# A change to a kernel

A Trainium2 kernel in Tile. Each change is traced through the code before it is run; then its result is given, and at the end why.

## The inputs

From the reference program:

~~~python
D_MODEL = 1024
BATCH = 1
SEQ = 512
DEPTH = 2
HEAD_DIM = 64
A_HEADS = 6
A_PATTERNS = ((128, 1), (512, 4), (2048, 16))
B_HEADS = 5
B_QK_DIM = 32
B_V_DIM = 64
C_HEADS = 5
C_Q_RANK = 192
C_KV_RANK = 128
C_NOPE_DIM = 64
C_ROPE_DIM = 32
C_V_DIM = 64
C_ROPE_THETA = 10000.0
ROPE_THETA = 500000.0
ROPE_FRACTION = 4
IN_COLS = (A_HEADS * HEAD_DIM, A_HEADS * HEAD_DIM, A_HEADS * HEAD_DIM,
           B_HEADS * 2 * B_QK_DIM, B_HEADS * 2 * B_QK_DIM, B_HEADS * B_V_DIM,
           C_Q_RANK, C_KV_RANK, C_ROPE_DIM)
IN_WIDTH = sum(IN_COLS)
MIX_WIDTH = A_HEADS * HEAD_DIM + B_HEADS * B_V_DIM + C_HEADS * C_V_DIM
N_EXPERTS = 16
CAPACITY_FACTOR = 2
EXPERT_FF = 1408
Q_BLOCK = 128
NORM_EPS = 1e-6
SUBLN_EPS = 1e-5
NEG_INF = -1e30
kernel_name = 'hybrid_dilated_diff_mla_ec_encoder'
_drawn_inputs = setup_inputs
def setup_inputs(seed: int = 0) -> dict:
    key = jax.random.key(seed)
    ks = jax.random.split(key, 24)
    f32 = jnp.float32
    def nrm(k, shape, fan_in):
        return jax.random.normal(k, shape, f32) * (fan_in ** -0.5)
    def gain(k, shape):
        return 1.0 + 0.02 * jax.random.normal(k, shape, f32)
    x = jax.random.normal(ks[0], (BATCH, SEQ, D_MODEL), f32)
    offsets = jax.random.randint(ks[1], (BATCH, 1), 0, 1024)
    positions = (jnp.arange(SEQ, dtype=jnp.int32)[None, :] + offsets).astype(jnp.int32)
    return {
        'x': x,
        'positions': positions,
        'attn_norm_g': gain(ks[2], (DEPTH, D_MODEL)),
        'w_in': nrm(ks[3], (DEPTH, D_MODEL, IN_WIDTH), D_MODEL),
        'lam_q1': 0.1 * jax.random.normal(ks[4], (DEPTH, B_QK_DIM), f32),
        'lam_k1': 0.1 * jax.random.normal(ks[5], (DEPTH, B_QK_DIM), f32),
        'lam_q2': 0.1 * jax.random.normal(ks[6], (DEPTH, B_QK_DIM), f32),
        'lam_k2': 0.1 * jax.random.normal(ks[7], (DEPTH, B_QK_DIM), f32),
        'diff_subln_g': gain(ks[8], (DEPTH, B_V_DIM)),
        'mla_q_norm_g': gain(ks[9], (DEPTH, C_Q_RANK)),
        'mla_w_uq': nrm(ks[10], (DEPTH, C_Q_RANK, C_HEADS * (C_NOPE_DIM + C_ROPE_DIM)), C_Q_RANK),
        'mla_kv_norm_g': gain(ks[11], (DEPTH, C_KV_RANK)),
        'mla_w_ukv': nrm(ks[12], (DEPTH, C_KV_RANK, C_HEADS * (C_NOPE_DIM + C_V_DIM)), C_KV_RANK),
        'dil_out_g': gain(ks[13], (DEPTH, A_HEADS * HEAD_DIM)),
        'mla_out_g': gain(ks[14], (DEPTH, C_HEADS * C_V_DIM)),
        'w_out': nrm(ks[15], (DEPTH, MIX_WIDTH, D_MODEL), MIX_WIDTH),
        'ffn_norm_g': gain(ks[16], (DEPTH, D_MODEL)),
        'w_router': nrm(ks[17], (DEPTH, D_MODEL, N_EXPERTS), D_MODEL),
        'w_gate': nrm(ks[18], (DEPTH, N_EXPERTS, D_MODEL, EXPERT_FF), D_MODEL),
        'w_up': nrm(ks[19], (DEPTH, N_EXPERTS, D_MODEL, EXPERT_FF), D_MODEL),
        'w_down': nrm(ks[20], (DEPTH, N_EXPERTS, EXPERT_FF, D_MODEL), EXPERT_FF),
        'final_norm_g': gain(ks[21], (D_MODEL,)),
    }
def setup_inputs(seed=0):
    import zlib
    import numpy as np
    out = dict(_drawn_inputs(seed))
    spreads = {}
    factors = {'lam_q1': 2.934,
     'lam_q2': 7.34,
     'lam_k2': 3.576,
     'diff_subln_g': 4.299,
     'mla_q_norm_g': 4.434,
     'mla_kv_norm_g': 2.698,
     'dil_out_g': 3.372,
     'mla_out_g': 3.927,
     'ffn_norm_g': 3.528,
     'final_norm_g': 2.776}
    for name, (base, spread) in spreads.items():
        noise = np.random.default_rng([zlib.crc32(name.encode()), seed]).standard_normal(out[name].shape)
        drawn = base * np.exp(spread * noise) if base else spread * noise
        out[name] = __import__('jax').numpy.asarray(drawn.astype(out[name].dtype))
    for name, factor in factors.items():
        out[name] = (out[name] * factor).astype(out[name].dtype)
    return out
~~~

## The kernel

This version passes the check below. Parts that the changes do not touch are left out, as marked.

~~~python
import math
from contextlib import ExitStack
import numpy as np
import concourse.bass as bass
import concourse.tile as tile
from concourse import mybir
from concourse.masks import make_identity
from concourse._compat import with_exitstack
F32 = mybir.dt.float32
F32R = mybir.dt.float32r
I32 = mybir.dt.int32
U32 = mybir.dt.uint32
AF = mybir.ActivationFunctionType
ALU = mybir.AluOpType
AX = mybir.AxisListType
PSUM = bass.MemoryType.PSUM
DRAM = bass.MemoryType.DRAM
P = 128
S = 512
D = 1024
L = 2
NT = S // P
KD = D // P
E = 16
FF = 1408
NJ = FF // P
CAP = 64
SLOT = 3072
RING = 3
EXTRA = 12
SEQ = "xxxxx0xxxx21hxxx"
TLAG = 2
W_AT = [59, 60, 62, 63, 64, 65, 67, 68]
FILL = {n: 2 for n in range(70, 80)}
SPAN = 2 * FF
LAG = 4
FIRST = 256
PB = 9
RB = 24
SA = 64 ** -0.5
SB = 32 ** -0.5
SC = 96 ** -0.5
BIG = 1.0e30
TWO_PI = 6.283185
INV_A = [1.0, 0.193922758102417, 0.03760603070259094, 0.00729266507551074, 0.001414213445968926,
         0.00027424818836152554, 5.3182957344688475e-05, 1.0313385246263351e-05]
INV_B = [1.0, 0.03760603070259094, 0.001414213445968926, 5.3182957344688475e-05]
INV_C = [1.0, 0.5623413324356079, 0.3162277638912201, 0.17782793939113617, 0.10000000149011612,
# ... lines 49 to 51 left out
SHUF_A = [i ^ 8 if i < 16 else i for i in range(32)]
SHUF_B = [i ^ 4 if i < 8 else i for i in range(32)]
SHUF_C = [i ^ 16 for i in range(32)]
PG_Q, PG_KV, PG_MIX, PG_LAM, PG_WR, PG_FFN, PG_N = 0, 2, 3, 11, 139, 267, 275
CN_INV, CN_MIXS, CN_MIXE, CN_BS, CN_REST, CN_N = 0, 1, 17, 81, 86, 89
ORDER = [6, 11, 7, 12, 8, 13, 9, 14, 10, 15, 0, 1, 2, 3, 4, 5]
def twelve_bits(v, n):
    out, rest = [], v
    for _ in range(n):
        m, e = math.frexp(rest)
        piece = math.ldexp(math.floor(m * 4096.0), e - 12)
        out.append(piece)
        rest -= piece
    return out
@with_exitstack
def body(ctx, tc, x_in, pos, w_in, w_uq, w_ukv, w_out, w_gate, w_up, w_down, gatt, gfin, params, consts, band, sel, out):
    nc = tc.nc
    cp = ctx.enter_context(tc.tile_pool(name="cp", bufs=1))
    ring = ctx.enter_context(tc.tile_pool(name="ring", bufs=1, reuse_waits="tile"))
    pp = ctx.enter_context(tc.tile_pool(name="pp", bufs=8, space=PSUM))
    dp = ctx.enter_context(tc.tile_pool(name="dp", bufs=1, space=DRAM))
    uid = [0]
    def nm(s):
        uid[0] += 1
        return f"{s}_{uid[0]}"
    def bank():
        return pp.tile([P, 512], F32, tag="ps", name=nm("ps"))
    state = {"extra": None}
    def slot(tag):
        return ring.tile([P, SLOT], F32, tag=tag, name=nm("slot"))
    def load(src, a, b):
        s = state["extra"]()
        v = s[:, : a * b].rearrange("p (a b) -> p a b", a=a)
        ins = nc.sync.dma_start(v, src)
        tc.keep_in_program_order(ins)
        return v
    cn = cp.tile([P, CN_N], F32, name="cn")
    x = cp.tile([P, NT, D], F32, name="x")
    gcol = cp.tile([P, L, KD], F32, name="gcol")
# ... lines 91 to 93 left out
    mhalf = cp.tile([P, 8], F32, name="mhalf")
    nc.vector.memset(mhalf, -0.5)
    ident = cp.tile([P, P], F32, name="ident")
    make_identity(nc, ident)
    ones = cp.tile([P, 1], F32, name="ones")
    nc.vector.memset(ones, 1.0)
    iota = cp.tile([P, P], F32, name="iota")
    tab_d = dp.tile([6, P, S], F32, name="tab_d")
    xs_d = [dp.tile([S, D], F32, name=f"xs_d{l}") for l in range(L)]
    bst_d = [dp.tile([P, 20, S], F32, name=f"bst_d{l}") for l in range(L)]
    ast_d = [dp.tile([6, P, 3, S], F32, name=f"ast_d{l}") for l in range(L)]
    def power(pool, v, n):
        r = pool.tile([P, 8], F32, tag="rr", bufs=RB, name=nm("r"))[:, :n]
        nc.gpsimd.tensor_tensor(r, v, mhalf[:, :n], op=ALU.pow)
        return r
    def row_rstd(pool, ss, n, eps):
        v = pool.tile([P, 8], F32, tag="rr", bufs=RB, name=nm("v"))[:, :1]
        nc.vector.tensor_scalar(v, ss, 1.0 / n, eps, op0=ALU.mult, op1=ALU.add)
        return power(pool, v, 1)
    def make_angles(pool):
        iota_i = pool.tile([P, S], I32, tag="P", bufs=PB, name="iota_i")[:, :P]
        nc.gpsimd.iota(iota_i, pattern=[[1, P]], base=0, channel_multiplier=0)
        nc.gpsimd.tensor_copy(iota, iota_i)
        sl = pool.tile([P, 6 * P], F32, tag="pt", bufs=4, name="sl")
        nc.sync.dma_start(sl, sel)
        w = [pool.tile([P, S], F32, tag="P", bufs=PB, name=f"tabw{i}").rearrange("p (a b) -> p a b", a=4) for i in range(2)]
# ... lines 120 to 124 left out
        V = nc.vector
        def frac(t):
            yield V.tensor_copy(ni, t)
            yield V.tensor_copy(nf, ni)
            yield V.tensor_sub(t, t, nf)
        def wrap(t):
            yield V.tensor_scalar(nf, t, 0.5, None, op0=ALU.is_gt)
            yield V.tensor_sub(t, t, nf)
            yield V.tensor_scalar(nf, t, -0.5, None, op0=ALU.is_lt)
            yield V.tensor_add(t, t, nf)
# ... lines 135 to 155 left out
        def sines():
            got = []
            for src, tag in ((f, "w0"), (u, "w1")):
                wide = pool.tile([P, S], F32, tag=tag, name=f"wide_{tag}")
                nc.gpsimd.memset(wide, 0.0)
                for t in range(NT):
                    q = slice(32 * t, 32 * t + 32)
                    nc.scalar.activation(wide[q, t * P : (t + 1) * P], src[q], AF.Sin, scale=TWO_PI)
                got.append(wide)
            return sl, got[0], got[1]
        return steps(), sines
    def make_tables(tabs, sl, cs, sn):
        for i in range(6):
            pt = bank()
            nc.tensor.matmul(pt, sl[:, i * P : (i + 1) * P], cs if i % 2 == 0 else sn, start=True, stop=True)
            q = slice(0, P) if i < 4 else slice(64, 96)
            if i % 2 == 0:
                nc.vector.tensor_scalar(tabs[i][q], pt[q], cn[q, CN_REST + i // 2 : CN_REST + i // 2 + 1], None, op0=ALU.add)
            else:
                nc.vector.tensor_copy(tabs[i][q], pt[q])
            nc.scalar.dma_start(tab_d[i, q], tabs[i][q])
    def attention(l, ap, wk, op):
        lam_init = 0.8 - 0.6 * math.exp(-0.3 * l)
        tab_c = ap.tile([P, 2, S], F32, name="tab_c")
        pg = ap.tile([P, PG_N], F32, name="pg")
        bandt = ap.tile([P, 896], F32, name="bandt")
        uq0 = ap.tile([P, 480], F32, name="uq0")
        uq1 = tab_c[0:64, 1, :480]
        ukv = ap.tile([P, 5, P], F32, name="ukv")
        rb = wk.tile([P, S], F32, tag="P", bufs=PB, name="rb")
        xh = op.tile([P, KD, S], F32R, tag="big", name="xh")
        xl = [wk.tile([P, 4, S], F32R, tag="st", bufs=4, name=nm("xl")) for _ in range(2)]
        def pump(n):
            for _ in range(n):
                next(steps, None)
# ... lines 191 to 203 left out
        def fetch():
            if len(loaded) < len(plan):
                c0, n, _ = plan[len(loaded)]
                v = slot(f"s{(len(loaded) + 2) % RING}")[:, : KD * n].rearrange("p (k f) -> p k f", k=KD)
                cuts = (0, 128, n) if not loaded else (0, n)
                for a, b in zip(cuts, cuts[1:]):
                    nc.sync.dma_start(v[:, :, a:b], w_in[l, :, c0 + a : c0 + b].rearrange("(k p) f -> p k f", p=P))
                loaded.append(v)
# ... lines 212 to 222 left out
        def weigh(i):
            if i < len(chunks):
                gi, cols, ks = chunks[i]
                for a, m in cols:
                    v = loaded[gi][:, ks[0] : ks[-1] + 1, a : a + m]
                    g = gcol[:, l, ks[0] : ks[-1] + 1].unsqueeze(2).to_broadcast([P, len(ks), m])
                    tc.keep_in_program_order(nc.gpsimd.tensor_tensor(v, v, g, op=ALU.mult))
        def split(i):
# ... lines 231 to 234 left out
            w = wk.tile([P, 2 * KD * P], F32R, tag="pt", bufs=4, name=nm("w"))[:, : 2 * len(ks) * n].rearrange("p (c k f) -> p c k f", c=2, k=len(ks))
# ... lines 236 to 243 left out
        def turn_x(t):
            for h in range(2):
                pt = bank()
                for k in range(4):
                    nc.tensor.transpose(pt[:, k * P : (k + 1) * P], x[:, t, (h * 4 + k) * P : (h * 4 + k + 1) * P], ident)
                pv = pt.rearrange("p (k s) -> p k s", k=4)
                hv = xh[:, h * 4 : h * 4 + 4, t * P : (t + 1) * P]
                nc.scalar.copy(hv, pv)
                nc.vector.tensor_tensor(xl[h][:, :, t * P : (t + 1) * P], pv, hv.bitcast(F32), op=ALU.subtract)
        def row_norms():
            ss = wk.tile([P, 8], F32, tag="rr", bufs=RB, name=nm("ss"))[:, :NT]
            for t in range(NT):
                junk = wk.tile([P, D], F32, tag="pt", bufs=4, name=nm("junk"))
                nc.scalar.activation(junk, x[:, t, :], AF.Square, accum_out=ss[:, t : t + 1])
            v = wk.tile([P, 8], F32, tag="rr", bufs=RB, name=nm("v"))[:, :NT]
            nc.vector.tensor_scalar(v, ss, 1.0 / D, 1e-6, op0=ALU.mult, op1=ALU.add)
            return power(wk, v, NT)
        def spread(r):
            b = bank()
            for t in range(NT):
                nc.tensor.matmul(b[:, t * P : (t + 1) * P], r[:, t : t + 1].to_broadcast([P, P]), ident, start=True, stop=True)
            nc.scalar.copy(rb, b)
# ... lines 266 to 277 left out
        def get_lam():
            lam4 = ap.tile([P, 2], F32, name="lam4")
            ljunk = ap.tile([P, 32], F32, name="ljunk")
            for i in range(2):
                a = PG_LAM + 64 * i
                tc.keep_in_program_order(nc.vector.tensor_mul(ljunk, pg[:, a : a + 32], pg[:, a + 32 : a + 64]))
                nc.vector.tensor_reduce(lam4[:, i : i + 1], ljunk, axis=AX.X, op=ALU.add)
            nc.scalar.activation(lam4, lam4, AF.Exp)
            nc.vector.tensor_sub(neglam, lam4[:, 1:2], lam4[:, 0:1])
            nc.vector.tensor_scalar(neglam, neglam, lam_init, None, op0=ALU.subtract)
            tc.keep_in_program_order(nc.vector.tensor_mul(mixg, pg[:, PG_MIX : PG_MIX + 8], cn[:, CN_MIXS + 8 * l : CN_MIXS + 8 * l + 8]))
        def rope(ps, dst, lo, hi, cos, sin, scale, shuf):
            raw = wk.tile([P, S], F32, tag="w0", name=nm("raw"))
            nc.vector.scalar_tensor_tensor(raw[lo:hi], ps, scale, rb[lo:hi], op0=ALU.mult, op1=ALU.mult)
            sw = wk.tile([P, S], F32, tag="w1", name=nm("sw"))
            nc.vector.stream_shuffle(sw[lo:hi], raw[lo:hi], shuf)
            rc = wk.tile([P, S], F32, tag="w2", name=nm("rc"))
            nc.gpsimd.tensor_tensor(rc[lo:hi], raw[lo:hi], cos[lo:hi], op=ALU.mult)
            nc.vector.tensor_tensor(sw[lo:hi], sw[lo:hi], sin[lo:hi], op=ALU.mult)
            nc.vector.tensor_tensor(dst, rc[lo:hi], sw[lo:hi], op=ALU.add)
        cqn2 = ap.tile([P, 2, S], F32, name="cqn")
        cqn = [cqn2[:, 0], tab_c[0:64, 0], cqn2[:, 1]]
        krope = ap.tile([P, 2, S], F32R, name="krope")
        vA = ap.tile([P, NT, 384], F32, name="vA")
        vB = ap.tile([P, NT, 320], F32, name="vB")
        vC = ap.tile([P, NT, 320], F32, name="vC")
        neglam = cp.tile([P, 1], F32, tag="neglam", name=nm("neglam"))
        mixg = cp.tile([P, KD], F32, tag="mixg", name=nm("mixg"))
        sq, cqr = {}, {}
        tabs = []
        def post_c(i, m):
            def go(b):
                n = min(m, 64) if i == 1 else m
                sq[i] = wk.tile([P, S], F32, tag="P", bufs=PB, name=nm("sq"))
                cqr[i] = wk.tile([P, S], F32, tag="P", bufs=PB, name=nm("cqr"))
                nc.vector.tensor_tensor(cqr[i][:n], b[:n], rb[:n], op=ALU.mult)
                nc.scalar.activation(sq[i][:n], cqr[i][:n], AF.Square)
                if i == 1:
                    roped = wk.tile([P, S], F32, tag="w3", name=nm("roped"))[64:96]
                    rope(b[64:96], roped, 64, 96, tabs[4], tabs[5], 1.0, SHUF_C)
                    nc.scalar.copy(krope[64:96, 0], roped)
                    nc.vector.tensor_tensor(krope[64:96, 1], roped, krope[64:96, 0].bitcast(F32), op=ALU.subtract)
            return go
        def c_sums():
            ps = bank()
            for t in range(NT):
                q = slice(t * P, (t + 1) * P)
                nc.tensor.matmul(ps[:, t : t + 1], sq[0][:, q], ones, start=True, stop=False)
                nc.tensor.matmul(ps[:, t : t + 1], sq[1][:64, q], ones[:64], start=False, stop=True)
                nc.tensor.matmul(ps[:, 4 + t : 5 + t], sq[2][:, q], ones, start=True, stop=True)
            v = wk.tile([P, 8], F32, tag="rr", bufs=RB, name=nm("v"))
            nc.vector.tensor_scalar(v[:, 0:4], ps[:, 0:4], 1.0 / 192, 1e-6, op0=ALU.mult, op1=ALU.add)
            nc.vector.tensor_scalar(v[:, 4:8], ps[:, 4:8], 1.0 / 128, 1e-6, op0=ALU.mult, op1=ALU.add)
            sq["r"] = power(wk, v, 8)
        def c_scale():
            for i0, i1, parts in ((0, 4, ((0, P, PG_Q), (1, 64, PG_Q + 1))), (4, 8, ((2, P, PG_KV),))):
                b = bank()
                for t in range(NT):
                    nc.tensor.matmul(b[:, t * P : (t + 1) * P], sq["r"][:, i0 + t : i0 + t + 1].to_broadcast([P, P]), ident, start=True, stop=True)
                for i, n, g in parts:
                    nc.vector.scalar_tensor_tensor(cqn[i][:n], cqr[i][:n], pg[:n, g : g + 1], b[:n], op0=ALU.mult, op1=ALU.mult)
        def c_values():
            for t in range(NT):
                pv = bank()
                nc.tensor.matmul(pv[:, :320].rearrange("p (h c) -> p h c", h=5), cqn[2][:, t * P : (t + 1) * P], ukv[:, :, 64:128], start=True, stop=True)
                nc.scalar.copy(vC[:, t, :], pv[:, :320])
        def halves(roped):
            hi = wk.tile([P, S], F32R, tag="P", bufs=PB, name=nm("hi"))
            lo = wk.tile([P, S], F32R, tag="P", bufs=PB, name=nm("lo"))
            nc.scalar.copy(hi, roped)
            nc.vector.tensor_tensor(lo, roped, hi.bitcast(F32), op=ALU.subtract)
            return hi.bitcast(F32), lo.bitcast(F32)
        def post_b(j):
            def go(b):
                roped = wk.tile([P, S], F32, tag="w3", name=nm("roped"))
                rope(b, roped, 0, P, tabs[2], tabs[3], cn[:, CN_BS + j : CN_BS + j + 1], SHUF_B)
                hi, lo = halves(roped)
                for r0, r1 in ((0, P),) if j != 2 else ((0, 64), (64, P)):
                    m0, m1 = 4 * j + r0 // 32, 4 * j + r1 // 32
                    for c, part in enumerate((hi, lo, hi, lo) if m0 < 10 else (hi, hi, lo, lo)):
                        nc.sync.dma_start(bst_d[l][32 * c : 32 * c + 32, m0:m1, :].rearrange("r m s -> m r s"), part[r0:r1])
            return go
        def post_a(j):
            def go(b):
                roped = wk.tile([P, S], F32, tag="w3", name=nm("roped"))
                rope(b, roped, 0, P, tabs[0], tabs[1], -SA if j < 3 else 1.0, SHUF_A)
                for c, part in enumerate(halves(roped)):
                    for i in range(2) if j > 2 else (c,):
                        h = 2 * (j % 3)
                        nc.sync.dma_start(ast_d[l][h : h + 2, 64 * i : 64 * i + 64, 0 if j < 3 else 1 + c, :], part)
            return go
        events = {}
        def at(step, order, fn):
            events.setdefault(step, []).append((order, len(events.get(step, ())), fn))
        def head_A(h):
            st = []
            def prep(n):
                s = wk.tile([P, 4, S], F32R, tag="st", bufs=4, name=nm("sa"))
                nc.gpsimd.dma_start(s[:, 0:3, :], ast_d[l][h])
                st.append(s)
            def score(ps, t, m):
                for c in range(2):
                    nc.tensor.matmul(ps, st[0][:, 0, t * P : (t + 1) * P], st[0][:, 1 + c, :], start=(c == 0), stop=(c == 1))
            return prep, score, True, 1, vA[:, :, h * 64 : h * 64 + 64]
        def head_B(h):
            st = []
            def prep(n):
                s = wk.tile([P, 4, S], F32R, tag="st", bufs=4, name=nm("st"))
                nc.gpsimd.dma_start(s.rearrange("p (c a) s -> p c (a s)", c=2), bst_d[l].rearrange("p (c a) s -> p c (a s)", c=2)[:, :, 2 * h * S : (2 * h + 2) * S])
                st.append(s)
            def score(ps, t, m):
                nc.tensor.matmul(ps, st[0][:, m, t * P : (t + 1) * P], st[0][:, 2 + m, :], start=True, stop=True)
            return prep, score, False, 2, vB[:, :, h * 64 : h * 64 + 64]
        def head_C(h):
            qk = []
            def prep(n):
                keep = {}
                def stack():
                    qk.append(wk.tile([P, 4, S], F32R, tag="st", bufs=4, name=nm("sc")))
                    nc.gpsimd.dma_start(qk[0][64:96, 2:4], krope[64:96].bitcast(F32))
                def up():
                    bq, bk = bank(), bank()
                    nc.tensor.matmul(bq[0:96], uq0[:, h * 96 : h * 96 + 96], cqn[0], start=True, stop=False)
                    nc.tensor.matmul(bq[0:96], uq1[:, h * 96 : h * 96 + 96], cqn[1], start=False, stop=True)
                    nc.tensor.matmul(bk[0:64], ukv[:, h, 0:64], cqn[2], start=True, stop=True)
                    keep["bq"], keep["k"] = bq, bk
                def out_q():
                    keep["q"] = q = wk.tile([P, S], F32, tag="w2", name=nm("q"))
                    nc.scalar.activation(q[0:96], keep["bq"][0:96], AF.Copy, scale=-SC)
                def hold_k():
                    kr = wk.tile([P, S], F32, tag="w3", name=nm("kr"))
                    nc.scalar.copy(kr[0:64], keep["k"][0:64])
                    keep["k"] = kr
                def out_k():
                    nc.scalar.copy(qk[0][0:64, 2], keep["k"][0:64])
                    nc.vector.tensor_tensor(qk[0][0:64, 3], keep["k"][0:64], qk[0][0:64, 2].bitcast(F32), op=ALU.subtract)
                V = nc.vector if n <= 0 else nc.gpsimd
                def turn_q():
                    keep["sw"] = sw = wk.tile([P, S], F32, tag="w1", name=nm("sw"))
                    nc.vector.stream_shuffle(sw[64:96], keep["q"][64:96], SHUF_C)
                    nc.gpsimd.tensor_tensor(keep["q"][64:96], keep["q"][64:96], tab_c[64:96, 0], op=ALU.mult)
                def mul_q():
                    V.tensor_tensor(keep["sw"][64:96], keep["sw"][64:96], tab_c[64:96, 1], op=ALU.mult)
                def add_q():
                    V.tensor_tensor(keep["q"][64:96], keep["q"][64:96], keep["sw"][64:96], op=ALU.add)
                def split_q():
                    nc.scalar.copy(qk[0][0:96, 0], keep["q"][0:96])
                    V.tensor_tensor(qk[0][0:96, 1], keep["q"][0:96], qk[0][0:96, 0].bitcast(F32), op=ALU.subtract)
# ... lines 426 to 432 left out
            def score(ps, t, m):
                s = qk[0]
                for n, (i, j) in enumerate(((0, 2), (1, 2), (0, 3))):
                    nc.tensor.matmul(ps, s[:96, i, t * P : (t + 1) * P], s[:96, j], start=(n == 0), stop=(n == 2))
# ... lines 437 to 442 left out
        def small():
            return wk.tile([P, 8], F32, tag="rr", bufs=RB, name=nm("sm"))
        def least(ps, mn, t):
            if t is None:
                nc.vector.tensor_reduce(mn, ps, axis=AX.X, op=ALU.min)
            else:
                o0 = 384 - t * P
                nc.vector.tensor_tensor_reduce(out=ps, in0=ps, in1=bandt[:, o0 : o0 + S], scale=1.0, scalar=3.0e38, op0=ALU.add, op1=ALU.min, accum_out=mn)
        def expo(ps, mn, lcol):
            e = wk.tile([P, S], F32, tag="P", bufs=PB, name=nm("P"))
            nc.scalar.activation(e, ps, AF.Exp, bias=mn, scale=-1.0, accum_out=lcol)
            return e
# ... lines 455 to 457 left out
            def scores():
                for m in range(maps):
                    ps.append(bank())
                    score(ps[m], t, m)
            def maxima():
                for m in range(maps):
                    mn.append(small()[:, :1])
                    least(ps[m], mn[m], t if masked else None)
            def exps():
                if maps == 2:
                    ls.append(small()[:, :1])
                for m in range(maps):
                    es.append(expo(ps[m], mn[m], ls[m]))
                keep[n] = es[0]
            def mix():
                nc.vector.reciprocal(ls[1], ls[1])
                nc.vector.scalar_tensor_tensor(ls[1], ls[1], neglam, lcol, op0=ALU.mult, op1=ALU.mult)
                nc.vector.scalar_tensor_tensor(es[0], es[1], ls[1], es[0], op0=ALU.mult, op1=ALU.add)
# ... lines 476 to 482 left out
        def turn(n):
            m, i, t = units[n]
            e, pt = ent.pop(n), pairs[m][0][i]
            b = bank()
            for kc in range(NT):
                nc.tensor.transpose(b[:, kc * P : (kc + 1) * P], e[:, kc * P : (kc + 1) * P], ident)
            def evac():
                bv = b.rearrange("p (k s) -> p k s", k=NT)
                dv = pt[:, :, t * P : (t + 1) * P]
                if True:
                    nc.scalar.copy(dv, bv)
                else:
                    nc.vector.tensor_copy(dv, bv)
            at(n + LAG + 1, 1, evac)
        def values(m, s):
            pts, lp = pairs[m]
# ... lines 499 to 503 left out
            def copy():
                keep["o"] = oc = wk.tile([P, S], F32, tag="w3", name=nm("oc"))
                nc.scalar.copy(oc, o)
                keep["l"] = l2 = wk.tile([P, 8], F32, tag="lp", bufs=4, name=nm("l2"))
                nc.vector.tensor_mul(l2, lp, lp)
                nc.vector.tensor_mul(l2, l2, cn[:, CN_MIXE + 8 * m : CN_MIXE + 8 * m + 8])
            def back():
                keep["t"] = tk = bank()
                for t in range(NT):
                    nc.tensor.transpose(tk[:, t * P : (t + 1) * P], keep["o"][:, t * P : (t + 1) * P], ident)
            def square():
                keep["q"] = sq_ = wk.tile([P, S], F32, tag="w0", name=nm("sq"))
                nc.scalar.activation(sq_, keep["t"], AF.Square)
            def total():
                ss = wk.tile([P, 8], F32, tag="lp", bufs=4, name=nm("ss"))
                nc.vector.tensor_reduce(ss, keep["q"].rearrange("p (g c) -> p g c", c=64), axis=AX.X, op=ALU.add)
                nc.vector.scalar_tensor_tensor(ss, ss, 1.0 / 64, keep["l"], op0=ALU.mult, op1=ALU.add)
                keep["r"] = r = wk.tile([P, 8], F32, tag="lp", bufs=4, name=nm("r"))
                nc.gpsimd.tensor_tensor(r, ss, mhalf, op=ALU.pow)
            def scale():
                keep["y"] = y = wk.tile([P, S], F32, tag="w0", name=nm("y"))
                nc.vector.tensor_tensor(y.rearrange("p (g c) -> p g c", c=64), keep["t"].rearrange("p (g c) -> p g c", c=64), keep["r"].unsqueeze(2).to_broadcast([P, 8, 64]), op=ALU.mult)
            def forth():
                keep["b"] = b = bank()
                for t in range(NT):
                    nc.tensor.transpose(b[:, t * P : (t + 1) * P], keep["y"][:, t * P : (t + 1) * P], ident)
            def place():
                if m >= 6:
                    ol.append(wk.tile([P, S], F32R, tag="w1", name=nm("ol")))
                nc.scalar.activation(oh[:, m, :], keep["b"], AF.Copy, scale=mixg[:, m : m + 1])
                nc.vector.scalar_tensor_tensor(ol[m], keep["b"], mixg[:, m : m + 1], oh[:, m, :].bitcast(F32), op0=ALU.mult, op1=ALU.subtract)
            for d, o_, fn in ((1, 2, copy), (2, 6, back), (3, 2, square), (4, 2, total), (6, 2, scale), (7, 6, forth), (8, 2, place)):
                at(s + d, o_, fn)
        for pos, h in enumerate(ORDER):
            first = 8 * (pos // 2)
            n = -3 if pos == 0 else max(8, first - 7) if h < 11 else 0 if pos == 3 else first - 6
            at(n, -1, lambda pos=pos, n=n: heads[pos][0](n))
        def start(n):
            m, i, t = units[n]
            if m not in pairs:
                pairs[m] = [wk.tile([P, NT, S], F32, tag="pt", bufs=4, name=nm("pt")) for _ in range(2)], wk.tile([P, 8], F32, tag="lq", bufs=3, name=nm("lq"))
            _, score, masked, maps, _ = heads[2 * m + i]
            unit(n, score, masked, pairs[m][1][:, 2 * t + i : 2 * t + i + 1], maps, ent)
        last = len(units)
        def step(n):
            if 0 <= n < last:
                start(n)
            if 0 <= n - LAG < last:
                at(n, 4, lambda n=n: turn(n - LAG))
                if units[n - LAG][1:] == (1, NT - 1):
                    at(n + 2, 6, lambda n=n: values(units[n - LAG][0], n + 2))
            while events.get(n):
                events[n].sort(key=lambda q: q[:2])
                events[n].pop(0)[2]()
            events.pop(n, None)
        hooks = {4: c_sums, 5: get_lam, 6: c_scale, 7: c_values}
        hooks.update({i: lambda i=i: step(i - feature_major) for i in range(8, feature_major)})
        pump(100)
        held = []
        for i in range(len(chunks)):
            w, m = ready
            if i < feature_major:
                b = bank()
                passes = ((0, lambda k: xh[:, k, :]), (0, lambda k: xl[k // 4][:, k % 4, :]), (1, lambda k: xh[:, k, :]))
                order = [(j, k) for j in range(3) for k in range(KD)] if i == 0 else [(j, k) for k in range(KD) for j in range(3)]
                for n, (j, k) in enumerate(order):
                    nc.tensor.matmul(b[:m], w[:, passes[j][0], k, :m], passes[j][1](k), start=(n == 0), stop=(n == 3 * KD - 1))
            else:
                ks = chunks[i][2]
                if ks[0] == 0:
                    acc = [bank() for _ in range(NT)]
                for kk, k in enumerate(ks):
                    for t in range(NT):
                        q = slice(t * P, (t + 1) * P)
                        for j, (c, xs) in enumerate(((0, xh[:, k, q]), (1, xh[:, k, q]), (0, xl[k // 4][:, k % 4, q]))):
                            nc.tensor.matmul(acc[t][:, :m], xs, w[:, c, kk, :], start=(k == 0 and j == 0), stop=(k == KD - 1 and j == 2))
                    if kk == 0:
                        step(i - feature_major)
            if i + 1 < len(chunks):
                ready = split(i + 1)
            if i == 2:
                tab_ab = wk.tile([P, 4, S], F32, tag="pt", bufs=4, name="tab_ab")
# ... lines 586 to 592 left out
            if i < feature_major:
                held.append((posts[i], b))
                if i == 1:
                    spread(rstd)
                if i > 0:
                    for fn, b in held:
                        fn(b)
                    held = []
            elif ks[-1] == KD - 1:
                dst = vB if chunks[i][0] == 5 else vA
                for t in range(NT):
# ... lines 604 to 606 left out
        oh = op.tile([P, KD, S], F32R, tag="big", name="oh")
        raw, wh, wl = {}, {}, {}
        def fetch_out(k0, k1, v):
            for j in range(2):
                h, step_ = ORDER[2 * k0 + j], ORDER[2 * k0 + 2 + j] - ORDER[2 * k0 + j] if k1 > k0 + 1 else 1
                src = w_out[l].rearrange("(h r) d -> r h d", r=64)[:, h : h + (k1 - k0 - 1) * step_ + 1 : step_, :]
                nc.sync.dma_start(v[64 * j : 64 * j + 64], src)
            for k in range(k0, k1):
                raw[k] = v[:, k - k0, :]
        va = slot("s0")[:, : 3 * D].rearrange("p (k f) -> p k f", k=3)
        vb = slot("s1")[:, : 3 * D].rearrange("p (k f) -> p k f", k=3)
        fetch_out(0, 3, va)
        fetch_out(3, 5, vb[:, 0:2])
        fetch_out(5, 6, vb[:, 2:3])
        vc = ring.tile([P, 6, S], F32R, tag="s2", name=nm("ol"))
        ol = [vc[:, m, :] for m in range(6)]
        def split_w(k):
            if k == 6:
                v = ring.tile([P, 3, D], F32R, tag="s1", name=nm("w6"))
                wh[6], wl[6], wh[7] = ([v[:, i, h * S : h * S + S] for h in range(2)] for i in range(3))
            elif k == 7:
                wl[7] = [wk.tile([P, S], F32R, tag="w2", name=nm("wl")) for h in range(2)]
            else:
                v = wk.tile([P, 2, D], F32R, tag="pt" if k in (2, 3) else "st", bufs=4, name=nm("w"))
                wh[k], wl[k] = ([v[:, i, h * S : h * S + S] for h in range(2)] for i in range(2))
                nc.scalar.copy(v[:, 0, :], raw[k])
                nc.vector.tensor_tensor(v[:, 1, :], raw[k], v[:, 0, :].bitcast(F32), op=ALU.subtract)
                return
            for h in range(2):
                part = raw[k][:, h * S : h * S + S]
                nc.scalar.copy(wh[k][h], part)
                nc.vector.tensor_tensor(wl[k][h], part, wh[k][h].bitcast(F32), op=ALU.subtract)
        for k in range(KD):
            at(W_AT[k], 7, lambda k=k: split_w(k))
        at(W_AT[2], 8, lambda: fetch_out(6, 8, slot("s0")[:, : 2 * D].rearrange("p (k f) -> p k f", k=2)))
        blocks = {}
        def product(t):
            if t not in blocks:
                blocks[t] = [0, bank(), bank()]
            i = blocks[t][0]
            blocks[t][0] += 1
            k = i if t < 2 else (0, 1, 4, 5, 2, 3, 6, 7)[i]
            q = slice(t * P, (t + 1) * P)
            hi, lo = oh[:, k, q], ol[k][:, q]
            for j, (o, w) in enumerate(((hi, wh[k]), (hi, wl[k]), (lo, wh[k]))):
                for h in range(2):
                    nc.tensor.matmul(blocks[t][1 + h], o, w[h], start=(i == 0 and j == 0), stop=(i == KD - 1 and j == 2))
        def residual(t):
            for h in range(2):
                xv = x[:, t, h * 512 : h * 512 + 512]
                nc.vector.tensor_tensor(xv, blocks[t][1 + h], xv, op=ALU.add)
        def project(t):
            product(t)
            if blocks[t][0] == KD:
                residual(t)
            return blocks[t][0] < KD
        n = len(chunks) - feature_major
        while n < last or any(k >= n for k in events):
            for _ in range(FILL.get(n, 0)):
                t = next((t for t in range(2) if blocks.get(t, [0])[0] < KD - 1), None)
                if t is not None:
                    product(t)
            step(n)
            n += 1
        return project
    for l in range(L):
        with ExitStack() as es:
            ap = es.enter_context(tc.tile_pool(name=f"at{l}", bufs=1, reuse_waits="tile"))
            wk = es.enter_context(tc.tile_pool(name=f"wk{l}", bufs=2, reuse_waits="tile"))
            op = es.enter_context(tc.tile_pool(name=f"op{l}", bufs=1, side="right", reuse_waits="tile"))
            project = attention(l, ap, wk, op)
            spots = {}
            def spot(tag, shape, n, name, dtype=F32):
                if tag not in spots or spots[tag][1] + n > spots[tag][2]:
                    size = 2048 if tag == "pt" else S
                    spots[tag] = [wk.tile([P, size], F32, tag=tag, **({"bufs": 4} if tag == "pt" else {}), name=nm(name)), 0, size]
                v, o, _ = spots[tag]
                spots[tag][1] += n
                v = v[: shape[0], o : o + n]
                if dtype != F32:
                    v = v.bitcast(dtype)
                return v if len(shape) == 2 else v.rearrange("p (a b) -> p a b", a=shape[1])
            pg = cp.tile([P, 136], F32, tag="pgf", name=nm("pgf"))
            nc.scalar.dma_start(pg, params[l, :, PG_WR : PG_WR + 136])
            gf = pg[:, 128:136]
            wr = pg[:, 0:128].rearrange("p (k e) -> p k e", k=KD)
            nc.vector.tensor_tensor(wr, wr, gf.unsqueeze(2).to_broadcast([P, KD, E]), op=ALU.mult)
            rows_f = cp.tile([P, 16], F32, tag="rows_f", bufs=2, name=nm("rows_f"))
            rows_u = cp.tile([P, 8], U32, tag="rows_u", bufs=2, name=nm("rows_u"))
            size = (FIRST, S - FIRST)
            aff = [spot("w0", [E, n], n, "aff") for n in size]
            spare = [spot("w0", [E, n], n, "spare") for n in size]
            vals = [spot("w3", [E, CAP], CAP, "vals") for _ in range(2)]
            idx = [spot("w3", [E, CAP], CAP, "idx", U32) for _ in range(2)]
            junk = [spot("pt", [P, S], S, "junk") for _ in range(2)]
            xTs = [spot("pt", [P, 4, P], S, "xT") for _ in range(2)]
            xss = [spot("pt", [P, D], D, "xs") for _ in range(2)]
            xTs.append(spot("w3", [P, 4, P], S, "xT"))
            turns = {"xT": 0, "junk": 0}
            def rr():
                return wk.tile([P, 8], F32, tag="rr", bufs=RB, name=nm("rr"))[:, :1]
            ss, pl, rs = {}, {}, {}
            def square(t, h):
                if h == 0:
                    ss[t] = wk.tile([P, 8], F32, tag="rr", bufs=RB, name=nm("ss"))[:, :2]
                nc.scalar.activation(junk[h], x[:, t, h * S : (h + 1) * S], AF.Square, accum_out=ss[t][:, h : h + 1])
            def stats(t):
                v, r = rr(), rr()
                nc.vector.tensor_add(v, ss[t][:, 0:1], ss[t][:, 1:2])
                nc.vector.tensor_scalar(v, v, 1.0 / D, 1e-6, op0=ALU.mult, op1=ALU.add)
                nc.gpsimd.tensor_tensor(r, v, mhalf[:, :1], op=ALU.pow)
                rs[t] = r
            def save(t):
                xs = xss[t % 2]
                nc.scalar.activation(xs, x[:, t, :], AF.Copy, scale=rs[t])
                nc.gpsimd.dma_start(xs_d[l][t * P : (t + 1) * P, :], xs)
            def logits(t, h):
# ... lines 724 to 729 left out
                def go():
                    if h == 0:
                        pl[t] = bank()
                    for k in range(4):
                        kk = 4 * h + k
                        nc.tensor.matmul(pl[t][:, :E], xT[:, k, :], wr[:, kk, :], start=(kk == 0), stop=(kk == KD - 1))
                return go
            def choose(t):
# ... lines 738 to 740 left out
                a = wk.tile([P, E], F32, tag="a", bufs=2, name=nm("a"))
                asum = rr()
                nc.scalar.activation(a, pl[t][:, :E], AF.Exp, bias=mx, scale=rs[t], accum_out=asum)
                nc.vector.reciprocal(asum, asum)
                nc.vector.tensor_scalar(a, a, asum, None, op0=ALU.mult)
                def go():
                    pa = bank()
                    nc.tensor.transpose(pa[:E, :P], a, ident)
                    g, o = (0, t * P) if t * P < FIRST else (1, t * P - FIRST)
                    nc.vector.tensor_copy(aff[g][:, o : o + P], pa[:E, :P])
                return go
            def best(h):
                for i in range(8):
                    o = (i if h == 0 else 7 - i) * 8
                    v8 = vals[h][:, o : o + 8]
                    src, dst = (aff, spare)[i % 2][h], (spare, aff)[i % 2][h]
                    nc.vector.max(v8, src)
                    if i < 7:
                        nc.vector.match_replace(dst, v8, src, -1.0)
                    nc.vector.max_index(idx[h][:, o : o + 8], v8, src)
            go = {}
            def turn_x(t, h):
                go[t, h] = logits(t, h)
            def add_up(t):
                go.pop((t, 0))()
                go.pop((t, 1))()
                go[t] = choose(t)
                save(t)
            def settle(t):
                go.pop(t)()
                if (t + 1) * P == FIRST:
                    best(0)
            def hook(t):
                return [lambda: turn_x(t, 0)], [lambda: turn_x(t, 1), lambda: stats(t)], [lambda: add_up(t)], [lambda: settle(t)]
            def squares(t):
                for h in range(2):
                    square(t, h)
            a0, a1, a2 = hook(0), hook(1), hook(2)
            for t in range(2):
                while project(t):
                    pass
                squares(t)
            between = {0: a0[0], 2: a0[1], 4: a0[2], 5: a1[0], 7: a0[3] + a1[1], 9: a1[2], 11: a1[3], 17 - TLAG: a2[0], 19 - TLAG: a2[1], 20 - TLAG: a2[2]}
            for i, t in enumerate([2] * TLAG + [2, 3] * (KD - TLAG) + [3] * TLAG):
                for fn in between.pop(i, ()):
                    fn()
                if not project(t):
                    squares(t)
            for i in sorted(between):
                for fn in between[i]:
                    fn()
            t = NT - 1
            turn_x(t, 0)
            settle(t - 1)
            turn_x(t, 1)
            stats(t)
            add_up(t)
            settle(t)
            best(1)
            ia = spot("w3", [E, CAP], CAP, "ia")
# ... lines 801 to 808 left out
            nc.vector.tensor_max(vb, vals[0], vb)
            nc.vector.tensor_scalar(ib, ib, float(FIRST), None, op0=ALU.add)
            nc.vector.tensor_sub(ia, ia, ib)
            nc.vector.tensor_mul(ia, ia, first)
# ... lines 813 to 820 left out
        with tc.tile_pool(name=f"fx{l}", bufs=1, reuse_waits="tile") as fx, tc.tile_pool(name=f"fw{l}", bufs=2, side="right", reuse_waits="tile") as fw:
            hold = {"n": 0, "x": 0}
            def wide():
                return fw.tile([P, SPAN], F32, tag="hx", bufs=1, name=nm("hx"))
            def extra():
                n = hold["n"]
                hold["n"] += 1
                kind = SEQ[n] if n < len(SEQ) else SEQ.replace("h", "")[(n - len(SEQ)) % (len(SEQ) - 1)]
                if kind == "h":
                    return wide()
                if kind in "012":
                    return slot("s" + kind)
                i = hold["x"] % EXTRA
                hold["x"] += 1
                return fx.tile([P, SPAN], F32, tag=f"xslot{i}", name=nm("xslot"))
            state["extra"] = extra
            def gather(p):
                xg = fw.tile([P, D], F32, tag="xy", bufs=1, name=nm("xg"))
                nc.gpsimd.indirect_dma_start(out=xg, out_offset=None, in_=xs_d[l], in_offset=bass.IndirectOffsetOnAxis(ap=rows_u[:, p : p + 1], axis=0))
                return xg
            def tokens(p, xg):
                xe = fw.tile([P, KD, P], F32, tag="xe", bufs=1, name=nm("xe"))
                for h in range(2):
                    b = bank()
                    for k in range(4):
                        nc.tensor.transpose(b[:, k * P : (k + 1) * P], xg[:, (h * 4 + k) * P : (h * 4 + k + 1) * P], ident)
                    nc.vector.tensor_tensor(xe[:, h * 4 : h * 4 + 4, :], b.rearrange("p (k s) -> p k s", k=4), gf[:, h * 4 : h * 4 + 4].unsqueeze(2).to_broadcast([P, 4, P]), op=ALU.mult)
                oh = fw.tile([P, S], F32R, tag="oh", bufs=1, name=nm("oh"))
                for t in range(NT):
                    nc.vector.tensor_scalar(oh[:, t * P : (t + 1) * P], iota, float(t * P), rows_f[:, p : p + 1], op0=ALU.add, op1=ALU.is_equal)
                return xe, oh
            def scatter(oh, y):
                for t in range(NT):
                    for h in range(2):
                        b = bank()
                        nc.tensor.matmul(b, oh[:, t * P : (t + 1) * P].bitcast(F32), y[:, h * 512 : h * 512 + 512], start=True, stop=True)
                        xv = x[:, t, h * 512 : h * 512 + 512]
                        nc.vector.tensor_tensor(xv, b, xv, op=ALU.add)
# ... lines 859 to 862 left out
            for p in range(8):
# ... lines 864 to 907 left out
                if p < 7:
                    y = fw.tile([P, D], F32, tag="xy", bufs=1, name=nm("y"))
# ... lines 910 to 919 left out
            def last_scatter(t):
                for h in range(2):
                    b = bank()
                    for part in (yh, yl):
                        nc.tensor.matmul(b, oh[:, t * P : (t + 1) * P], part[:, h * 512 : h * 512 + 512], start=(part is yh), stop=(part is yl))
                    xv = x[:, t, h * 512 : h * 512 + 512]
                    nc.vector.tensor_tensor(xv, b, xv, op=ALU.add)
# ... lines 927 to 929 left out
            else:
# ... lines 931 to 934 left out
                rs = cp.tile([P, 3, NT], F32, name="rs")
                def scale_out(t):
                    nc.vector.scalar_tensor_tensor(outs[t], x[:, t, :], rs[:, 2, t : t + 1], gt, op0=ALU.mult, op1=ALU.mult)
                    (nc.sync if t % 2 == 0 else nc.scalar).dma_start(out[t * P : (t + 1) * P, :], outs[t])
# ... lines 939 to 947 left out
def shape_constants():
# ... lines 949 to 952 left out
    head = np.repeat(ORDER, 64)
# ... lines 954 to 975 left out
    return consts, band, np.tile(sel.reshape(32, 6 * P), (4, 1))
_INS = ["x", "positions", "w_in", "mla_w_uq", "mla_w_ukv", "w_out", "w_gate", "w_up", "w_down", "gatt", "gfin", "params", "consts", "band", "sel"]
# ... lines 978 to 999 left out
def kernel(**inputs):
# ... lines 1001 to 1005 left out
    for name in _INS:
        v = np.ascontiguousarray(got[name])
        arrays[f"in_{name}_dram"] = v
        args.append(nc.dram_tensor(f"in_{name}_dram", v.shape, mybir.dt.from_np(v.dtype), kind="ExternalInput").ap())
    args.append(nc.dram_tensor("out_0_dram", (S, D), F32, kind="ExternalOutput").ap())
# ... lines 1011 to 1015 left out
~~~

## The check

Each version is built for the chip and then run in the instruction-level simulator with its race detector on. The run must end, and the outputs must be finite and agree with the reference within bounds. A version can fail by a data race, a semaphore race, a deadlock, NaN or inf, wrong values, a read of memory that it has not written, or a refusal by the build. The simulator fills memory that was never written with NaN and refuses most reads of bytes that still belong to an earlier tile. Tile gives a tile its slot at its first write; tiles of one tag take their slots in the order in which the code first writes them, while other ready work may be reordered; a deadlock over slots is found when the kernel is built. The race detector takes semaphore waits and drains, with what follows from them, as order. Queue order serves between TensorE's matmuls and transposes, except in the row-tile case below; on another engine it does not order a compute instruction's write after an earlier compute instruction's read, whatever the distance. It also counts as data races, when nothing orders them, two engines on one PSUM bank and 32-partition quadrant, reads included; two matmuls from different row tiles of one tiling mode into one bank and quadrant; and two Pool instructions in which different Q7 cores both read or both write the same 16 partitions, the cores being counted from each operand's start partition. A wait on an engine's compute instruction covers its earlier compute instructions. Most reads of SBUF or PSUM bytes last written under another tensor's name are refused, padding included.

## Change 1, to the kernel above

~~~diff
--- before.py
+++ after.py
@@ -29,7 +29,7 @@
 RING = 3
 EXTRA = 12
 SEQ = "xxxxx0xxxx21hxxx"
-TLAG = 2
+TLAG = 8
 W_AT = [59, 60, 62, 63, 64, 65, 67, 68]
 FILL = {n: 2 for n in range(70, 80)}
 SPAN = 2 * FF
~~~

### Trace

1. The diff has one hunk: `TLAG` goes from 2 to 8. Printed uses are the keys `17 - TLAG`, `19 - TLAG`, `20 - TLAG` in `between`, and the list `[2] * TLAG + [2, 3] * (KD - TLAG) + [3] * TLAG`. Touched through them: the order of `project(2)`/`project(3)`, their banks in tag `ps`, the router steps for x blocks 0 to 2, tags `w0`, `w3`, `pt`, `rr`, `a`, and DRAM `xs_d`.

2. The list, KD = 8. Before: 2 + 12 + 2 = 16 entries, eight of each block. After: eight 2s, nothing from `[2, 3] * 0`, then eight 3s, again 16. Does each block still get eight products? At i = 7 `blocks[2][0]` reaches 8, so `residual(2)` and `squares(2)` are emitted; at i = 15 the same for block 3. The start flag at i == 0 and the stop flag at i == KD - 1 are per block. Counts agree.

3. PSUM: `blocks[2]` holds two banks from trip 0, and `blocks[3]` takes two at trip 8. Fewer accumulators overlap than before, each in its own bank. Nothing here adds pressure.

4. The keys with TLAG = 2 are 15, 17 and 18, beside the fixed 0, 2, 4, 5, 7, 9, 11. All ten are distinct. With TLAG = 8 they are 9, 11 and 12. The literal then reads `9: a1[2], 11: a1[3], 9: a2[0], 11: a2[1], 12: a2[2]`. Does Python merge them? It keeps the last value of a repeated key, so `a1[2]` and `a1[3]` vanish without an error.

5. From `hook(1)`, `a1[2]` is `[lambda: add_up(1)]` and `a1[3]` is `[lambda: settle(1)]`. Trips: i = 5 runs `turn_x(1, 0)`; i = 7 runs `settle(0)`, `turn_x(1, 1)`, `stats(1)`; i = 9 runs `turn_x(2, 0)`; i = 11 runs `turn_x(2, 1)`, `stats(2)`; i = 12 runs `add_up(2)`. The cleanup loop `for i in sorted(between)` finds nothing for block 1, because those entries never existed in the dict.

6. Are the kept block 2 steps early? `residual(2)` and `squares(2)` come at i = 7, before i = 9 and 11. Their x data and `ss[2]` have writers. That suspicion closes.

7. Does a Python lookup fail? `go[1, 0]` and `go[1, 1]` simply stay in the dict. The tail calls `settle(2)`, whose `go.pop(2)` was set by `add_up(2)`, then `add_up(3)` and `settle(3)`. No KeyError arises, so tracing continues.

8. What is lost with `add_up(1)`: logits of block 1, `choose(1)`, and `save(1)`, which alone writes `xs_d[l]` rows 128 to 255. With `settle(1)` go the copy into `aff[0][:, 128:256]` and, since `(t + 1) * P == FIRST` holds only for t = 1 (256), the only call of `best(0)`. `settle(0)` tests 128, `settle(2)` 384, `settle(3)` 512.

9. Who now writes `vals[0]` and `idx[0]`? Only `best(0)` does among the printed lines. `spot("w3", [E, CAP], ...)` makes them columns of one [P, 512] tile: vals at 0 to 63 and 64 to 127, idx at 128 to 191 and 192 to 255. `best(1)` writes only 64 to 127 and 192 to 255. Columns 0 to 63 get no write under this tile's name.

10. The read: `nc.vector.tensor_max(vb, vals[0], vb)` in the merge after `best(1)`. Its columns 0 to 63 on 16 partitions are unwritten by this tile. The slot was earlier used by `roped`, `kr` or `oc` tiles of tag `w3`, so the bytes still belong to an earlier tile. Lines 801 to 808 are left out; they could only read it sooner or, unseen, write it, and printed code gives no sign of a second writer.

11. Could slots of `w3` deadlock at build first? The tiles are the vals/idx tile, the third xT tile and the `ia` tile, in two slots. The selection of xT buffers is inside lines 724 to 729, left out. Dropped calls remove readers and writers; the vals/idx tile still gets its first write in `best(1)`, and the xT tile's last uses precede the merge. No printed line makes a cycle.

12. Later damage: `gather` may read `xs_d` rows 128 to 255, never written. That comes after the merge.

13. Forecast: the refused read of `vals[0]` occurs in layer 0 on every schedule, since no ordering can supply a missing writer. The unwritten `xs_d` rows rank behind it. Products and PSUM banks are sound. The expected failure is a read of unwritten or stale tile memory.

Verdict before the run: it reads memory that it has not written, or goes out of bounds (chance of passing: 2 in 100).

### Result

The version read memory that it had not written, or went out of bounds.

~~~text
RuntimeError: Attempt to read data for sbuf tensor vals_656_2795 (id: 460) accessed memory that's potentially conflicting with
  - oc_640_2687 (line 505, id: 448)
~~~

## Trying a fix

Steps 4, 8, 9 and 10 found this fault. The tile read, `vals_656_2795` (id 460), is the shared `w3` tile whose columns 0 to 63 only the lost `best(0)` writes; `oc_640_2687` (id 448, line 505) is that tag's earlier tile whose bytes remain there.

~~~diff
--- before.py
+++ after.py
@@ -781,5 +781,7 @@
                     pass
                 squares(t)
-            between = {0: a0[0], 2: a0[1], 4: a0[2], 5: a1[0], 7: a0[3] + a1[1], 9: a1[2], 11: a1[3], 17 - TLAG: a2[0], 19 - TLAG: a2[1], 20 - TLAG: a2[2]}
+            between = {0: a0[0], 2: a0[1], 4: a0[2], 5: a1[0], 7: a0[3] + a1[1], 9: a1[2], 11: a1[3]}
+            for i, fns in ((17 - TLAG, a2[0]), (19 - TLAG, a2[1]), (20 - TLAG, a2[2])):
+                between[i] = between.get(i, []) + fns
             for i, t in enumerate([2] * TLAG + [2, 3] * (KD - TLAG) + [3] * TLAG):
                 for fn in between.pop(i, ()):
~~~

Trip 9 now runs `add_up(1)` then `turn_x(2, 0)`, and trip 11 runs `settle(1)` then `turn_x(2, 1)` and `stats(2)`. This restores `best(0)`, the `aff[0]` columns and the `xs_d` rows. `residual(2)` and `squares(2)` still precede at trip 7. The new risk is the closer packing of router banks and rotating buffers, partly in left-out lines; block 3 holds only two of eight banks, and each old `a` tile is consumed before its successor's successor, so the risk is small. Chance of passing: 92 in 100.

The patched version passed the check.

The patched version passed, which confirms that merging the lists at keys 9 and 11 cures the fault. The order that `TLAG = 8` set out to give, all of block 2's products before block 3's, is kept, and nothing of the change is given up. The run does not show the margin in banks or rotating buffers, part of whose use lies in left-out lines, and the patched version was not run on a chip.

## Why change 1 failed

The deciding rule is Python's: a dict literal that repeats a key keeps only the last value. It is seen in the code; the message supplies only the refused read. Before the change these lines were protected by their keys 15, 17 and 18, which met none of the fixed ones. The message does not name the reading instruction; likely it is `nc.vector.tensor_max(vb, vals[0], vb)` or an unprinted line just before it. By the code a chip would be harmed too (not run): leftover bytes would enter the expert selection in place of the values and indices of `best(0)`, so the tokens of blocks 0 and 1 would not be ranked, and block 1's router scores would never be computed.

The trace in hindsight. Steps 4, 5, 8 and 9 decided the case, and they hold. The result settles step 10's doubt about which tile last held the slot: it was `oc`. It also settles that lines 801 to 808 hold no writer that rescues the read, and that no slot deadlock came first, which step 11 had argued partly past left-out xT lines. The layer in step 13 is not printed. Step 12's second fault, the `xs_d` rows 128 to 255 without a writer, never showed in a run; the patched version lacks it, because `add_up(1)` runs again at key 9 and calls `save(1)`.

To carry over. When a constant feeds computed keys of a dict literal that schedules work, evaluate every key and look for repeats; then, for each dropped callback, list the tiles and DRAM rows that only it writes.
